# A change to a kernel

A Trainium2 kernel in raw Bass. Each change is traced through the code before it is run; then its result is given, and at the end why.

## The inputs

From the reference program:

~~~python
D_MODEL = 1024
BATCH = 1
SEQ = 256
DEPTH = 2
PLE_DIM = 256
DIFF_HEADS = 8
DIFF_HEAD_DIM = 64
DIFF_V_DIM = 2 * DIFF_HEAD_DIM
MLA_HEADS = 8
MLA_Q_RANK = 384
MLA_KV_RANK = 256
MLA_NOPE_DIM = 64
MLA_ROPE_DIM = 32
MLA_V_DIM = 64
ROPE_THETA = 10000.0
REL_BUCKETS = 32
REL_MAX_DIST = 128
DENSE_FF = 2816
N_EXPERTS = 8
TOP_K = 2
EXPERT_FF = 3584
EXPERT_BLOCK = 128
Q_BLOCK = 128
EPS = 1e-5
DEEPNORM_ALPHA = (2.0 * DEPTH) ** 0.25
DEEPNORM_BETA = (8.0 * DEPTH) ** -0.25
N_DENSE = (DEPTH + 1) // 2
N_MOE = DEPTH // 2
DIFF_Q_COLS = DIFF_HEADS * 2 * DIFF_HEAD_DIM
DIFF_K_COLS = DIFF_HEADS * 2 * DIFF_HEAD_DIM
DIFF_V_COLS = DIFF_HEADS * DIFF_V_DIM
GATE_COLS = 2 * D_MODEL
IN_SIZES = (DIFF_Q_COLS, DIFF_K_COLS, DIFF_V_COLS, MLA_Q_RANK, MLA_KV_RANK, MLA_ROPE_DIM, GATE_COLS)
IN_SPLIT_IDX = [sum(IN_SIZES[:j + 1]) for j in range(len(IN_SIZES) - 1)]
IN_COLS = sum(IN_SIZES)
GRID_W = 64
EPS_2 = 1e-6
A_HEADS = 8
A_KV_HEADS = 2
A_HEAD_DIM = 64
A_BLOCK = 128
def setup_inputs(seed=0):
    out = dict(first_inputs(seed))
    for name, value in second_inputs(seed + 1).items():
        if name != "x":
            out[name + "_2"] = value
    return out
def setup_inputs(seed=0):
    import zlib
    import numpy as np
    out = dict(_drawn_inputs(seed))
    spreads = {}
    factors = {'b_gate': 4.847,
     'diff_subln_g': 3.43,
     'mla_q_norm_g': 4.995,
     'mla_kv_norm_g': 7.088,
     'q_norm_g_2': 8.0,
     'k_norm_g_2': 8.0}
    for name, (base, spread) in spreads.items():
        noise = np.random.default_rng([zlib.crc32(name.encode()), seed]).standard_normal(out[name].shape)
        drawn = base * np.exp(spread * noise) if base else spread * noise
        out[name] = jnp.asarray(drawn.astype(out[name].dtype))
    for name, factor in factors.items():
        out[name] = (out[name] * factor).astype(out[name].dtype)
    return out
~~~

## The kernel

This version passes the check below. Parts that the changes do not touch are left out, as marked.

~~~python
import math
from contextlib import ExitStack
from dataclasses import dataclass
import concourse.bass as bass
from concourse import mybir
from concourse.alu_op_type import AluOpType as ALU
F32 = mybir.dt.float32
F32R = mybir.dt.float32r
I32 = mybir.dt.int32
I16 = mybir.dt.int16
ACT = mybir.ActivationFunctionType
AX = mybir.AxisListType
# ... lines 13 to 18 left out
ALL = slice(None)
# ... lines 20 to 41 left out
    def up(self, name, *keys, by=1):
        if name not in self.sems:
            self.sems[name] = self.new(name)
        self.n[name] = self.n.get(name, 0) + by
        for key in keys:
            self.found[key] = (self.sems[name], self.n[name])
        return self.sems[name], by
    def at(self, *key):
        if self.known is None:
            return None, 0
        return self.known[key]
    def counted(self):
        self.known, self.found, self.n = self.found, {}, {}
class Memory:
    def __init__(self, nc, ctx):
        self.nc, self.serial = nc, 0
        t = lambda name, shape, dt=F32, c=ctx, side=None: self.new(name, shape, dt, c, side)
        hl = lambda name, shape, c, side=None: (self.new(name + "h", shape, F32R, c, side),
                                                self.new(name + "l", shape, F32R, c, side))
        self.ps = [ctx.enter_context(nc.psum_tensor(f"ps{i}", [128, 1024], F32)) for i in range(4)]
# ... lines 62 to 65 left out
        self.xT = hl("xT", [128, 8, 256], ctx, "right")
        self.ident = t("ident", [128, 128])
# ... lines 68 to 140 left out
    def moe(self, t, hl, c):
        self.y1 = t("y", [128, 2, 1024], F32, c)
        with ExitStack() as c0:
            self.gate, self.mask = t("gate", [128, 2, 8], F32, c0), t("mask", [128, 2, 8], F32, c0)
# ... lines 145 to 151 stand in the diff
                self.pf1, self.pTe1, self.gE1, self.gP1 = self.ple(t, hl, c1)
                self.lgt, self.rv = t("lgt", [128, 2, 8], F32, c1), t("rv", [128, 8], F32, c1)
# ... lines 154 to 159 stand in the diff
            self.gm, self.odn = t("gm", [128, 4, 2, 512], F32, c0), t("odn", [128, 2, 8, 64], F32, c0)
            with ExitStack() as c1:
# ... lines 162 to 197 left out
        self.S = [t(f"S{k}", [128, 2, 4, 64], F32, c) for k in range(2)]
        self.u, self.dwT, self.qdT = two("u", [128, 512]), two("wT", [128, 4, 128]), two("qdT", [128, 4, 128])
        self.R, self.W, self.Q = two("R", [128, 8, 128]), two("W", [128, 2, 512]), two("Q", [128, 512])
# ... lines 201 to 206 left out
    def __init__(self, stage, x, W, form, kt, n0, w, needs=()):
        self.stage, self.x, self.form, self.kt, self.n0, self.w, self.needs = stage, x, form, kt, n0, w, needs
# ... lines 209 to 213 left out
class Plan:
    def __init__(self, a, m, lead=True):
        self.a, self.m, self.slot, self.gemms, self.order = a, m, {}, {}, []
# ... lines 217 to 239 left out
    def mixer(self, i):
        a, m = self.a, self.m
        W = a["w_in"][i]
# ... lines 243 to 247 left out
        for cb in range(2):
# ... lines 249 to 286 left out
        for cb in (2, 3, 0, 1):
            job += self.gemm(("g", i, cb), "gate", m.xT, W, "a", 8, 3744 + 512 * cb, 512, xt)
        for cb in range(2):
# ... lines 290 to 306 left out
        for cb in range(2):
# ... lines 308 to 311 left out
        for cb in range(2):
# ... lines 313 to 316 left out
    def ffn(self, i):
# ... lines 318 to 320 left out
        for cb in range(2):
# ... lines 322 to 326 left out
        if i == 0:
            o += pg[0] + pg[1]
            for cb in range(6):
                for nm, W in (("w1", a["dense_w1"][0]), ("w3", a["dense_w3"][0])):
                    o += self.gemm((nm, cb), "ffn", m.xT, W, "b", 8, 512 * cb, min(512, 2816 - 512 * cb), xt)
            for cb in range(2):
                o += self.gemm(("w2", cb), "ffn", m.hT, a["dense_w2"][0], "a", 22, 512 * cb, 512,
                               [("hT", c) for c in range(6)])
# ... lines 335 to 366 stand in the diff
        o += [("rms", f"n{l}")]
        xt = [("xT", f"n{l}", 1)]
# ... lines 369 to 393 left out
        for cb in range(2):
            o += self.gemm(("od", l, cb), "merge2", m.obT3, a["w_o_dn_2"][l], "a", 4, 512 * cb, 512, [("odT", l)])
        o += [("mdT", l, 0), ("mdT", l, 1)]
        for cb in range(2):
# ... lines 398 to 434 left out
        for cb in range(6):
# ... lines 436 to 444 left out
class Engine:
    def __init__(self, k, e):
        self.e, self.p, self.m, self.a, self.c = e, k.plan, k.m, k.a, k.counts
        self.at = k.counts.at
        self.prev, self.next_unit, self.tiles = None, 0, 2
    def up(self, name, *keys):
        sem, by = self.c.up(name, *keys)
        self.prev = (sem, self.c.n[name])
        return sem, by
# ... lines 454 to 458 left out
    def psum(self, *key):
        return self.m.ps[self.p.slot[key]]
    def run(self):
        order, j = self.p.order, 0
# ... lines 463 to 500 left out
        self.prev, self.next_unit = state
class Tensor(Engine):
# ... lines 503 to 511 left out
    def fill(self, key, *free):
        s = min((s for s in range(4) if s not in self.open), key=lambda s: self.used[s])
        self.touch(s)
        for f in self.free[s]:
            self.e.wait_ge(*self.at(*f))
        self.free[s] = free
        self.p.slot[key] = s
        return self.m.ps[s]
# ... lines 520 to 526 left out
    def do(self, step):
        what, a = step[0], step[1:]
# ... lines 529 to 580 left out
        elif what == "pT":
            self.e.wait_ge(*self.at("ld", "pf", a[0]))
            self.turned("ple", self.m.pf if a[0] == 0 else self.m.pf1, ("pT",) + a, 0, 2)
        elif what == "count":
# ... lines 585 to 592 stand in the diff
            self.scatter(*a)
        elif what == "ctr":
# ... lines 595 to 607 left out
        elif what in ("dd", "de", "kq", "gram", "qkT", "t0", "lq", "lu", "du", "s1", "s2"):
# ... lines 609 to 628 left out
        ps, (xh, xl) = self.psum(*g), G.x
# ... lines 630 to 646 left out
    def unit(self, g, j):
# ... lines 648 to 653 left out
        (xh, xl), kt, last = G.x, G.kt, j == len(G.units) - 1
# ... lines 655 to 658 left out
        ps = self.psum(*g)
# ... lines 660 to 693 left out
        else:
            tiles = reversed(range(self.tiles)) if G.form == "m" else range(2)
            if early:
# ... lines 697 to 706 left out
                tiles = ()
# ... lines 708 to 733 left out
        ps = self.fill(key, key)
# ... lines 735 to 742 left out
            self.tile("ln", self.m.hrm, tag, t, ("rms", tag, t, 0), ("rms", tag, t, 1))
        elif tag != "f1":
            self.tile("ln", self.m.x, tag, t, *([("ld", "x", t)] * 2 if tag == "x0" else [("ln", tag, t, c) for c in range(2)]))
    def tile(self, stage, src, tag, t, *ready):
        ps = self.fill(("xT", tag, t), ("xT", tag, t))
        self.awake(ps, {("n0", 0): 12, ("f20", 1): 3, ("f21", 1): 3}.get((tag, t), 0))
        for c in range(2):
            self.e.wait_ge(*self.at(*ready[c]))
            for k in range(4 * c, 4 * c + 4):
                ins = self.e.transpose(ps[:, k * 128:k * 128 + 128], src[:, t, k * 128:k * 128 + 128], self.m.ident[:, :])
            ins.then_inc(*self.up("turned_" + stage, ("full", "xT", tag, t, c)))
# ... lines 754 to 758 left out
        ps = self.fill(key, key)
# ... lines 760 to 765 left out
        e, m, key = self.e, self.m, ("far", i)
        ps = self.fill(key, ("bias", i))
# ... lines 768 to 780 left out
        e, m, ps = self.e, self.m, self.psum("far", i)
# ... lines 782 to 800 left out
        ps = self.fill(("ms", i, hp), ("ms", i, hp))
# ... lines 802 to 810 left out
        ps = self.fill(key, key)
# ... lines 812 to 818 left out
        ps = self.fill(("mp", i, hp), ("ob", i, hp))
# ... lines 820 to 832 left out
        ps = self.fill(("ds", i, h), ("ds", i, h))
# ... lines 834 to 841 left out
        ps = self.fill(("dv", i, h), ("oa", i, h))
# ... lines 843 to 849 left out
        ps = self.psum("dv", i, h)
# ... lines 851 to 856 left out
        ins = e.matmul(ps[:, 512:640], m.wT[:, b, 256:384], v(0), start=True, stop=True)
        ins.then_inc(*self.up("mm_diff", ("full", "dv", i, h)))
        self.close("dv", i, h)
    def counts(self):
# ... lines 861 to 867 stand in the diff
    def open_expert(self, g):
        G, u = self.p.gemms[g], self.p.unit[g, 0]
        ps, (xh, xl), w = self.fill(g, ("ev",) + g), G.x, G.w
# ... lines 871 to 878 left out
    def count_tokens(self):
        e, m = self.e, self.m
        ps = self.fill(("pos",), ("cnt",))
        e.wait_ge(*self.at("mask"))
        e.wait_ge(*self.at("ld", "tri"))
        e.matmul(ps[:, 0:8], m.tri[:, 0, :], m.mask[:, 0, :], start=True, stop=True)
        e.matmul(ps[:, 8:16], m.tri[:, 1, :], m.mask[:, 0, :], start=True, stop=False)
        e.matmul(ps[:, 8:16], m.tri[:, 0, :], m.mask[:, 1, :], start=False, stop=True)
# ... lines 887 to 905 stand in the diff
        for s in range(2):
            for q in range(2):
                o = s * 256 + q * 128
                ins = e.transpose(ps[:, o:o + 128], m.selg[:, q, s * 128:s * 128 + 128], m.ident[:, :])
        ins.then_inc(*self.up("turned_moe", ("full", "turn", ex)))
    def across(self, ex, cb):
        e, m = self.e, self.m
        ps = self.fill(("ac", ex, cb), ("hTe", ex, cb))
# ... lines 914 to 919 left out
    def scatter(self, ex, cb):
        e, m = self.e, self.m
        ps = self.fill(("sc", ex, cb), ("y", ex, cb))
        e.wait_ge(*self.at("selgT", ex))
        e.wait_ge(*self.at("ev", "e2", ex, cb))
# ... lines 925 to 931 left out
        key = ("ctr", l, j)
        ps = self.fill(key, key)
# ... lines 934 to 941 left out
        ps = self.fill(("gTq", l), ("gTq", l))
# ... lines 943 to 948 left out
        ps = self.fill(("gTk", l), ("gTk", l))
# ... lines 950 to 958 left out
        ps = self.fill(("gs", l, hp), ("gexp", l, hp))
# ... lines 960 to 967 left out
        ps = self.fill(("gp", l, hp), ("ob2", l, hp))
# ... lines 969 to 978 left out
        if what in ("dd", "de", "kq", "gram", "qkT"):
# ... lines 980 to 984 left out
    def delta_front(self, what, l, t=0, d=0):
        e, m = self.e, self.m
        key = (what, l, t, d) if what in ("de", "qkT") else (what, l, t) if what != "dd" else (what, l)
# ... lines 988 to 1044 left out
        key = (what,) + a
# ... lines 1046 to 1076 left out
        ps = self.fill(("u", l, step), ("u", l, step, 1))
# ... lines 1078 to 1094 left out
    def delta_scan(self, what, l, step, n):
        e, m, N = self.e, self.m, (l, step, n)
        first, S = step == 0 and n == 0, m.S[n % 2]
        rows = [slice(64 * (n ^ d), 64 * (n ^ d) + 64) for d in range(2)]
        half = lambda h: slice(64 * (h % 2), 64 * (h % 2) + 64)
# ... lines 1100 to 1129 left out
        ps = self.fill(("s2",) + N, ("S",) + N)
# ... lines 1131 to 1148 left out
def half(k):
# ... lines 1150 to 1152 left out
def bands(ps, n=2):
    return ps[:, :].rearrange("p (t n) -> p t n", t=n)
# ... lines 1155 to 1164 left out
class Scalar(Engine):
# ... lines 1166 to 1173 left out
    def high(self, stage, key, src, dst):
        self.e.wait_ge(*self.at("full", *key))
        self.e.activation(dst, src, ACT.Copy).then_inc(*self.up("hi_" + stage, ("hiT",) + key))
# ... lines 1177 to 1183 left out
    def do(self, step):
        e, m, what, a = self.e, self.m, step[0], step[1:]
# ... lines 1186 to 1236 left out
        elif what == "gates":
            c = slice(2 * a[1], 2 * a[1] + 2)
            e.wait_ge(*self.at("ev", "g", a[0], 2 * a[1] + 1))
            e.activation(m.g[:, c], m.g[:, c], ACT.Sigmoid).then_inc(*self.up("a_gate", ("gate",) + a))
# ... lines 1241 to 1248 left out
        elif what == "pT":
            dst = m.pTe if a[0] == 0 else m.pTe1
# ... lines 1251 to 1270 stand in the diff
                .then_inc(*self.up("a_moe", ("selgT", a[0])))
        elif what == "across":
# ... lines 1273 to 1275 left out
            e.activation(m.hTe[0][:, 4 * cb:4 * cb + 4, 0:n], bands(self.psum("ac", ex, cb), 4)[:, :, 0:n], ACT.Copy) \
                .then_inc(*self.up("a_moe", ("hiT", "hTe", ex, cb)))
# ... lines 1278 to 1285 left out
        elif what == "sig":
# ... lines 1287 to 1289 left out
            e.activation(m.sgd, m.cv[a[1]][:, :, :], ACT.Sigmoid).then_inc(*self.up("a_conv", ("tsg",) + a))
        elif what == "ctr":
            e.wait_ge(*self.at("full", "ctr", *a))
            e.activation(m.qkv[:, a[1]], bands(self.psum("ctr", *a)), ACT.Copy).then_inc(*self.up("a_conv", ("ctr",) + a))
# ... lines 1294 to 1311 left out
        elif what in ("dd", "de", "kq", "qkT", "t0", "lq", "du", "s2"):
# ... lines 1313 to 1330 left out
    def product(self, g, G):
# ... lines 1332 to 1340 left out
        ps = self.psum(*g)
# ... lines 1342 to 1344 left out
        if nm in ("q", "k"):
            dst = m.qT if nm == "q" else m.kT
# ... lines 1347 to 1350 left out
        elif nm in ("cq", "ck"):
            dst = m.cq if nm == "cq" else m.ck
# ... lines 1353 to 1363 left out
        elif nm == "w1":
            if g[1]:
                e.wait_ge(*self.at("ev", "w3", g[1] - 1))
            e.activation(m.sgm[:, 0:2 * G.w], ps[:, 0:2 * G.w], ACT.Sigmoid).then_inc(*self.up("a_ffn", ("sgm", g[1])))
        elif nm == "pp":
            gP = m.gP if g[1] == 0 else m.gP1
            e.activation(gP[:, :, g[2], :], bands(ps), ACT.Copy).then_inc(*self.up("a_ple", ("ev",) + g))
        elif nm == "pg":
            if g[2]:
                e.wait_ge(*self.at("py", g[1], 0))
            e.activation(m.gE[:, :, :], bands(ps), ACT.Sigmoid).then_inc(*self.up("a_ple", ("ev",) + g))
        elif nm == "pr":
            c, o = g[1], 8 if g[1] == 0 else 0
            if c == 0:
                e.activation(m.lgt[:, :, :], bands(ps)[:, :, 0:8], ACT.Copy).then_inc(*self.up("a_route", ("logits",)))
            else:
                e.wait_ge(*self.at("py", 1, c - 1))
            e.activation(m.gE1[:, :, o:THIRD], bands(ps)[:, :, o:THIRD], ACT.Sigmoid).then_inc(*self.up("a_ple", ("ev",) + g))
        elif nm == "e1":
            ex, cb = g[1:]
# ... lines 1384 to 1395 stand in the diff
            e.activation(m.cin[g[2] % 2][:, :, 2:258], bands(ps, 4), ACT.Copy).then_inc(*self.up("a_conv", ("ev",) + g))
        elif nm == "zb":
            zr, k = m.odn[:, :, :, :].rearrange("p t h n -> p t (h n)"), g[2]
            if k == 0:
                e.activation(m.bd[:, :, :], bands(ps)[:, :, 0:32], ACT.Copy).then_inc(*self.up("a_beta", ("bdv", g[1])))
# ... lines 1401 to 1404 left out
        elif nm == "gm":
            e.activation(m.gm[:, (g[2] + 2) % 4], bands(ps), ACT.Sigmoid).then_inc(*self.up("a_gate2", ("ev",) + g))
# ... lines 1407 to 1409 left out
        elif nm == "ka":
            pv = ps[:, :].rearrange("p (t h n) -> p t h n", t=2, n=64)
            e.activation(m.qk[:, :, 8:10, :], pv[:, :, 0:2, :], ACT.Copy)
            e.activation(m.va[:, :, :, :], pv[:, :, 2:4, :], ACT.Copy).then_inc(*self.up("a_grid", ("ev",) + g))
# ... lines 1414 to 1457 left out
    def heads(self, stage, key, dst, h0, hc, dk):
        self.e.wait_ge(*self.at("full", *key))
        self.e.activation(dst[:, h0:h0 + hc, :],
                          self.psum(*key)[0:dk, 0:hc * 256].rearrange("p (h n) -> p h n", h=hc), ACT.Copy) \
            .then_inc(*self.up("a_" + stage, key))
    def soft(self, stage, s, mx, sm, b, parts, ready, key, src=None):
        src = s[:, b] if src is None else src
# ... lines 1465 to 1470 left out
        ins.then_inc(*self.up("a_" + stage, key))
    def layernorm(self, tag):
# ... lines 1473 to 1477 left out
        self.root(("ln", tag, 1))
        if tag in JOINT.values():
# ... lines 1480 to 1490 stand in the diff
        if tag == "n0":
            for t in range(2):
# ... lines 1493 to 1507 left out
    def squares(self, t):
        for c in range(2):
            self.e.wait_ge(*self.at("ln", "f1", t, c))
# ... lines 1511 to 1560 left out
    def copy(self, full, key, dst, o, n, parts=0):
        src = self.psum(*full)[:, o:o + n]
# ... lines 1563 to 1565 left out
class Vector(Engine):
# ... lines 1567 to 1573 left out
    def low(self, stage, key, src, dst, sl, *keys):
        self.e.wait_ge(*self.at("hiT", *key))
        self.e.tensor_tensor(dst[1][sl], src, dst[0][sl].bitcast(F32), ALU.subtract) \
            .then_inc(*self.up("lo_" + stage, key, *keys))
    def rsqrt(self, key, dst, src, scale, eps, post=1.0):
# ... lines 1579 to 1586 left out
    def do(self, step):
        e, m, what, a = self.e, self.m, step[0], step[1:]
# ... lines 1589 to 1649 left out
        elif what == "pT":
            self.low("ple", ("pT",) + a, bands(self.psum("pT", *a), 4)[:, 0:2, :], m.pTe if a[0] == 0 else m.pTe1,
# ... lines 1652 to 1659 stand in the diff
        elif what == "route":
            self.route()
        elif what == "count":
# ... lines 1663 to 1680 stand in the diff
            self.low("moe", ("hTe", ex, cb), bands(self.psum("ac", ex, cb), 4)[:, :, 0:n], m.hTe,
                     (ALL, slice(4 * cb, 4 * cb + 4), slice(0, n)))
        elif what == "scatter" and a != (7, 1):
            yy = m.y1[:, :, 512 * a[1]:512 * a[1] + 512]
            e.wait_ge(*self.prev)
            e.wait_ge(*self.at("full", "sc", *a))
            e.tensor_tensor(yy, yy, bands(self.psum("sc", *a)), ALU.add).then_inc(*self.up("d_moe", ("y",) + a))
# ... lines 1688 to 1740 left out
        elif what in ("dd", "de", "gram", "M0", "lu", "dr", "du"):
            self.delta(what, *a)
        elif what in ("s1", "s2"):
# ... lines 1744 to 1795 left out
    def put_bias(self, i):
        e, m, ps = self.e, self.m, self.psum("far", i)
        e.wait_ge(*self.at("full", "bias", i))
        if i < 8:
            k = slice(16 * i, 16 * i + 16)
            dst = m.bias[:, :, :].rearrange("p h (a n) -> p h a n", a=3)[:, :, 0:3:2, k]
            src = bands(ps)[:, :, 0:256].rearrange("p a (n x h) -> p x h a n", x=2, h=8)
            mask = m.cmask[:, :].rearrange("p (a n) -> p a n", a=3)[:, 0:3:2, k].unsqueeze(1).broadcast_to([128, 8, 2, 16])
        else:
            k = slice(128 + 32 * (i - 8), 160 + 32 * (i - 8))
            dst = m.bias[:, :, k]
# ... lines 1807 to 1825 left out
        c1, c2 = 6.28125, 0.0019350051879882812
        c3 = 2 * math.pi - c1 - c2
        src = m.ang
# ... lines 1829 to 1848 left out
        for nm, dst, n, g, gn, o in (("cq", m.cq, 384, m.gq, "gq", 0), ("ck", m.ck, 256, m.gk, "gk", 2)):
# ... lines 1850 to 1887 left out
    def heads_out(self, stage, full, sm, ob, key):
# ... lines 1889 to 1892 left out
        for q in range(2):
            po = bands(self.psum(*full))[:, :, (1 - q) * 64:(1 - q) * 64 + 64]
            oo = ob[:, 1 - q, 128 * hp:128 * hp + 128].rearrange("p (m n) -> p m n", m=2)
            rb = sm[:, b, q::2].unsqueeze(2).broadcast_to([128, 2, 64])
# ... lines 1897 to 1953 left out
    def layernorm(self, tag):
# ... lines 1955 to 1961 left out
        for t in range(2):
# ... lines 1963 to 1968 left out
                e.tensor_tensor(yy, yy, bands(self.psum("sc", 7, 1))[:, t, :], ALU.add).then_inc(*self.up("d_moe", ("y", 7, 1)))
# ... lines 1970 to 1984 left out
            e.wait_ge(*self.at("sqrt", "ln", tag, t))
            e.reciprocal(r, r).then_inc(*self.up("d_ln"))
            e.wait_ge(*self.prev)
            for c in range(2):
                k = slice(512 * c, 512 * c + 512)
                e.scalar_tensor_tensor(x[:, t, k], y[:, t, k], r, b[:, k], ALU.mult, ALU.add) \
                    .then_inc(*self.up("d_ln", ("ln", tag, t), ("ln", tag, t, c)))
# ... lines 1992 to 1997 left out
    def add_tile(self, g, t):
        e, m = self.e, self.m
        xx, ps = (m.y0 if g[0] == "w2" else m.x)[:, t, 512:1024], bands(self.psum(*g))[:, t, :]
        e.wait_ge(*self.at("full", *g, t))
        keys = [("ev",) + g + (t,)] + ([("ev",) + g] if t else [])
        if g[0] == "wo":
# ... lines 2004 to 2014 stand in the diff
        if g in JOINT:
            return
        if nm in ("q", "k", "v", "cq", "ck", "uq", "ukv", "pp", "pr", "e2", "dc", "gm", "qa", "ka"):
            return
        ps = self.psum(*g)
# ... lines 2020 to 2029 left out
        if nm == "g":
            for t in range(2):
                e.wait_ge(*self.at("ld", "g", *g[1:], t))
# ... lines 2033 to 2037 left out
        elif nm in ("bd", "od"):
            dst, gate = (m.m, m.g) if nm == "bd" else (m.md, m.gm)
# ... lines 2040 to 2055 left out
        elif nm in ("wo2", "dn"):
# ... lines 2057 to 2082 left out
            e.tensor_tensor(hh, bands(ps)[:, 0:self.tiles, :], hh, ALU.mult).then_inc(*self.up("d_moe", ("ev",) + g))
# ... lines 2084 to 2087 left out
            e.tensor_tensor(hh, bands(ps)[:, 0:self.tiles, :], hh, ALU.mult).then_inc(*self.up("d_moe", ("ev",) + g))
# ... lines 2089 to 2108 left out
    def rank(self):
        e, m = self.e, self.m
        e.wait_ge(*self.at("logits"))
        e.wait_ge(*self.at("ld", "rv"))
        rb = m.rv[:, :].unsqueeze(1).broadcast_to([128, 2, 8])
        wide = lambda x_: x_.unsqueeze(2).broadcast_to([128, 2, 8])
        for s in range(2):
            e.tensor_reduce(m.mm[:, s, :], m.lgt[:, :, :], AX.X, ALU.max).then_inc(*self.up("d_route"))
            e.wait_ge(*self.prev)
            e.tensor_tensor(m.ky[:, :, :], m.lgt[:, :, :], wide(m.mm[:, s, :]), ALU.is_equal).then_inc(*self.up("d_route"))
            e.wait_ge(*self.prev)
            e.tensor_tensor(m.ky[:, :, :], m.ky[:, :, :], rb, ALU.mult).then_inc(*self.up("d_route"))
            e.wait_ge(*self.prev)
            e.tensor_reduce(m.kx[:, :], m.ky[:, :, :], AX.X, ALU.max).then_inc(*self.up("d_route"))
            e.wait_ge(*self.prev)
            e.tensor_tensor(m.oh[:, s, :, :], rb, wide(m.kx[:, :]), ALU.is_equal).then_inc(*self.up("d_route"))
            e.wait_ge(*self.prev)
            if s == 0:
                e.scalar_tensor_tensor(m.lgt[:, :, :], m.oh[:, 0, :, :], -3.0e38, m.lgt[:, :, :], ALU.mult, ALU.add) \
                    .then_inc(*self.up("d_route"))
# ... lines 2129 to 2146 stand in the diff
        e.wait_ge(*self.prev)
        e.tensor_tensor(m.gate[:, :, :], m.oh[:, 0, :, :], m.oh[:, 1, :, :], ALU.add).then_inc(*self.up("d_route", ("routed",)))
    def count_tokens(self):
        e, m = self.e, self.m
        e.wait_ge(*self.at("full", "pos"))
        ps = self.psum("pos")
        e.tensor_copy(m.cnt[:, :], ps[0:1, 16:24])
        e.tensor_copy(m.pos[:, :, :], ps[:, 0:16].rearrange("p (t n) -> p t n", t=2)).then_inc(*self.up("d_route", ("cnt",)))
# ... lines 2155 to 2176 stand in the diff
    def rms(self, tag):
        e, m = self.e, self.m
# ... lines 2179 to 2190 left out
    def rms_tile(self, tag, t):
# ... lines 2192 to 2196 left out
        e.reciprocal(r, r).then_inc(*self.up("d_root"))
# ... lines 2198 to 2204 left out
    def head_norm(self, sem, key, x3, n, g, sq, o, scale, post, done, first=()):
# ... lines 2206 to 2351 left out
        before = (l, step, 0) if n else (l, 0, 1)
# ... lines 2353 to 2369 left out
        ps = self.psum("s2", *N)
# ... lines 2371 to 2419 left out
class Pool(Engine):
# ... lines 2421 to 2423 left out
    def load(self, key, dst, src):
        n = len(self.landed)
        if n >= NLOAD:
            self.e.wait_ge(*self.landed[n - NLOAD])
        name = f"load{n % NLOAD}"
        self.e.dma_start(dst, src).then_inc(*self.c.up(name, ("ld",) + key, by=16))
        self.landed.append((self.c.sems[name], self.c.n[name]))
    def rows(self, key, dst, src, n):
# ... lines 2432 to 2443 left out
    def do(self, step):
        e, m, w, what, a = self.e, self.m, self.a, step[0], step[1:]
# ... lines 2446 to 2467 left out
        elif what == "mT" and a[1] == 1:
            i = a[0]
            e.wait_ge(*self.at("full", "mT", i, 1))
            self.load(("pf", i), (m.pf if i == 0 else m.pf1)[:, :, :], w["p"][i].rearrange("a (t p) d -> p (a t) d", p=128))
# ... lines 2472 to 2487 stand in the diff
            e.wait_ge(*self.at("full", "e2", 7, 1))
            self.rows(("gn", "n0"), m.gn[:, :], w["norm_mix_g_2"][0:1, :], 1024)
# ... lines 2490 to 2496 left out
        elif what == "cstart":
            l = a[0]
            e.wait_ge(*self.at("xT", f"n{l}", 1))
# ... lines 2500 to 2523 left out
        elif what == "zn":
# ... lines 2525 to 2527 left out
            e.wait_ge(*self.at("ld", "ng", l))
# ... lines 2529 to 2537 left out
        elif what == "kd":
# ... lines 2539 to 2542 left out
            e.tensor_tensor(heads(m.kd[d][:, :]), heads(m.qkv[:, 1, t, :]),
                            m.dsm[:, 2, t, 8 * d:8 * d + 8].unsqueeze(2).broadcast_to([128, 8, 64]), ALU.mult) \
                .then_inc(*self.up("p_delta", ("kd",) + a))
        elif what == "fstart":
# ... lines 2547 to 2552 stand in the diff
        self.rows(("gk", i), m.gk[:, :], w["mla_kv_norm_g"][i:i + 1, :], 256)
    def delta_decayed(self, l, t, d):
# ... lines 2555 to 2576 left out
class Sync(Engine):
# ... lines 2578 to 2580 left out
    def run(self):
# ... lines 2582 to 2586 left out
        for u, (_, _, kc, _, w) in enumerate(p.units):
# ... lines 2588 to 2591 left out
            e.dma_start(m.raw[u % NRAW][:, 0:kc * w], src).then_inc(*self.c.up(f"raw{u % NRAW}", ("raw", u), by=16))
        e.wait_ge(*self.at("ev", "dn", 1, 0))
        for t in range(2):
            e.wait_ge(*self.at("ev", "dn", 1, 1, t))
            e.dma_start(self.out[0, t * 128:t * 128 + 128, :], m.x[:, t, :]).then_inc(*self.c.up("result", ("result",), by=16))
# ... lines 2597 to 2604 left out
def program(nc, a, out):
    with ExitStack() as ctx:
        m = Memory(nc, ctx)
# ... lines 2608 to 2613 stand in the diff
        k.counts.counted()
        block = ctx.enter_context(nc.Block())
        @block.sync
# ... lines 2617 to 2631 left out
def laid_out(units):
    import numpy as np
    rows = [W[k0 * 128:(k0 + kc) * 128, n0:n0 + w].reshape(kc, 128, w).transpose(1, 0, 2).reshape(-1)
# ... lines 2635 to 2643 left out
def constants():
# ... lines 2645 to 2651 left out
    pos = np.arange(256)
    row, col = (pos // 64).astype(f), (pos % 64).astype(f)
# ... lines 2654 to 2657 left out
    for low in (True, False):
# ... lines 2659 to 2667 left out
    step = np.tile(np.eye(32) - np.eye(32, k=1), (1, 4)).astype(f)
    own = np.zeros((128, 5), f)
    own[:, 0:4] = np.arange(128)[:, None] // 32 == np.arange(4)[None, :]
# ... lines 2671 to 2676 stand in the diff
    import numpy as np
    arrays, a = {}, {}
    again = {"positions_q": np.asarray(inputs["positions"]).reshape(2, 128).T,
# ... lines 2680 to 2700 left out
~~~

## The check

Each version is built for the chip and then run in the instruction-level simulator with its race detector on. The run must end, and the outputs must be finite and agree with the reference within bounds. A version can fail by a data race, a semaphore race, a deadlock, NaN or inf, wrong values, a read of memory that it has not written, or a refusal by the build. The simulator fills memory that was never written with NaN and refuses most reads of bytes that still belong to an earlier tile. The race detector takes semaphore waits and drains, with what follows from them, as order. Queue order serves between TensorE's matmuls and transposes, except in the row-tile case below; on another engine it does not order a compute instruction's write after an earlier compute instruction's read, whatever the distance. It also counts as data races, when nothing orders them, two engines on one PSUM bank and 32-partition quadrant, reads included; two matmuls from different row tiles of one tiling mode into one bank and quadrant; and two Pool instructions in which different Q7 cores both read or both write the same 16 partitions, the cores being counted from each operand's start partition. A wait on an engine's compute instruction covers its earlier compute instructions. Most reads of SBUF or PSUM bytes last written under another tensor's name are refused, padding included.

## Change 1, to the kernel above

~~~diff
--- before.py
+++ after.py
@@ -145,7 +145,10 @@
             self.pos, self.cnt = t("pos", [128, 2, 8], F32, c0), t("cnt", [1, 8], I32, c0)
             with ExitStack() as c1:
                 self.fg1, self.fb1 = t("fg", [128, 1024], F32, c1), t("fb", [128, 1024], F32, c1)
-            self.xs, self.iota = hl("xs", [128, 2, 1024], c0), t("iota", [128, 256], I16, c0)
+            self.xg, self.yg = t("xg", [128, 2, 1024], F32, c0), t("yg", [128, 2, 1024], F32, c0)
+            self.iota, self.idx = t("iota", [128, 256], I16, c0), t("idx", [128, 2], I32, c0)
+            self.row, self.gz = t("row", [128, 2, 2], I32, c0), t("gz", [128, 2, 2], F32, c0)
+            self.tokf, self.tok = t("tokf", [128, 2, 2], F32, c0), t("tok", [128, 2, 2], F32R, c0)
             self.sel, self.selg = t("sel", [128, 2, 256], F32R, c0), t("selg", [128, 2, 256], F32, c0)
             self.selgT = t("selgT", [128, 2, 256], F32, c0)
             with ExitStack() as c1:
@@ -154,6 +157,8 @@
                 self.ky, self.oh = t("ky", [128, 2, 8], F32, c1), t("oh", [128, 2, 2, 8], F32, c1)
                 self.mm, self.kx = t("mm", [128, 2, 2], F32, c1), t("kx", [128, 2], F32, c1)
                 self.g12, self.tri = t("g12", [128, 3, 2], F32, c1), t("tri", [128, 2, 128], F32, c1)
+                self.ri, self.rf = t("ri", [128, 4, 8], F32, c1), t("rf", [128, 3, 2], F32, c1)
+                self.off7 = t("off7", [128, 2, 2], F32, c1)
             self.hTe, self.hb = hl("hTe", [128, 28, 256], c0), t("hb", [128, 2, 2, 512], F32, c0)
     def second(self, t, hl, c):
         with ExitStack() as c0:
@@ -335,32 +340,39 @@
         else:
             W = a["w_route_gate"]
             pr = [self.gemm(("pr", c), "route", m.xT, W, "a", 8, THIRD * c, THIRD, xt) for c in range(3)]
-            o += [("rows",)] + pr[0] + [("rank",)] + pr[1][0:1] + [("count",)] + pr[1][1:2] + [("route",)] + pr[2][0:1]
-            o += [("counts",)] + pr[2][1:2] + [("gather", 0)]
+            o += [("rows",)] + pr[0] + [("rank",)] + pr[1][0:1] + [("count",), ("select", 0)] + pr[1][1:2]
+            o += [("index", 0), ("places",), ("route",)] + pr[2][0:1] + [("counts",)] + pr[2][1:2] + [("lift", 0)]
             self.moe()
         o += [("ln", f"f{i}")]
     def moe(self):
         a, m, o = self.a, self.m, self.order
         for ex in range(8):
             W1, W3, W2 = a["expert_w1"][0, ex], a["expert_w3"][0, ex], a["expert_w2"][0, ex]
-            xg = [("xg", ex, half, d0) for half in range(2) for d0 in (0, 4)]
+            xg = [("xT", f"e{ex}", 0)]
             o += [("gains",)] if ex == 7 else []
-            o += [("begin", ex), ("turn", ex)]
+            o += [("begin", ex), ("upper", ex)] + ([("turn", ex)] if ex == 7 else [])
             for cb in range(7):
                 o += self.gemm(("e1", ex, cb), "moe", m.xT, W1, "m", 8, 512 * cb, 512, xg)
                 if cb > 0:
                     o += [("across", ex, cb - 1)]
                 o += self.gemm(("e3", ex, cb), "moe", m.xT, W3, "m", 8, 512 * cb, 512, xg)
-                if cb == 5 and ex < 7:
+                if cb == 1 and ex < 7:
                     o += [("select", ex + 1)]
+                if cb == 2 and ex < 7:
+                    o += [("index", ex + 1)]
+                if ex == 7 and cb in (1, 3):
+                    o += [("fetch", cb // 2)]
+                if ex == 7 and cb in (2, 4):
+                    o += [("combine", cb // 2 - 1)]
             if ex < 7:
-                o += [("gather", ex + 1), ("across", ex, 6)]
+                o += [("lift", ex + 1), ("across", ex, 6)]
             e2 = [self.gemm(("e2", ex, cb), "moe", m.hTe, W2, "m", 28, 512 * cb, 512, [("hTe", ex, c) for c in range(7)])
                   for cb in range(2)]
-            n = 3 if ex == 7 else 7
-            if ex == 7:
-                o += e2[0][0:1] + [("across", 7, 6)]
-            o += e2[0][ex == 7:] + e2[1][0:n] + [("scatter", ex, 0)] + e2[1][n:] + [("scatter", ex, 1), ("finish", ex)]
+            if ex < 7:
+                o += e2[0] + e2[1] + [("finish", ex)]
+            else:
+                o += e2[0][0:1] + [("across", 7, 6)] + e2[0][1:] + e2[1][0:3] + [("scatter", 7, 0)] + e2[1][3:]
+                o += [("scatter", 7, 1), ("finish", 7)]
     def mixer2(self, l):
         a, m, o = self.a, self.m, self.order
         W = a["w_in_2"][l]
@@ -585,8 +597,13 @@
             self.count_tokens()
         elif what == "counts":
             self.counts()
-        elif what == "gather":
-            self.gather(*a)
+        elif what == "index":
+            self.index(*a)
+        elif what == "lift":
+            ex = a[0]
+            self.tile("moe", self.m.xg, f"e{ex}", 0, ("xg", ex, 0), ("xg", ex, 0))
+        elif what == "upper":
+            self.upper(*a)
         elif what == "across":
             self.across(*a)
         elif what == "scatter":
@@ -861,7 +878,8 @@
         self.e.wait_ge(*self.at("cnt"))
         self.count = [self.e.value_load(self.m.cnt[0:1, ex:ex + 1], min_val=0, max_val=256) for ex in range(8)]
     def expert(self, ex, j0, j1):
-        self.turn(ex)
+        if ex == 7:
+            self.turn(ex)
         self.opened = ("e1", ex, 0)
         self.open_expert(self.opened)
         super().expert(ex, j0, j1)
@@ -887,19 +905,29 @@
         e.matmul(ps[0:1, 16:24], m.tri[:, 1, 0:1], m.mask[:, 0, :], start=True, stop=False)
         ins = e.matmul(ps[0:1, 16:24], m.tri[:, 1, 0:1], m.mask[:, 1, :], start=False, stop=True)
         ins.then_inc(*self.up("mm_route", ("full", "pos")))
-    def gather(self, ex):
-        e, m = self.e, self.m
+    def index(self, ex):
+        e, m, key = self.e, self.m, ("idx", ex)
+        ps = self.fill(key, key)
         e.wait_ge(*self.at("sel", ex))
-        for half in range(2):
-            for d0 in (0, 4):
-                key = ("xg", ex, half, d0)
-                ps = self.fill(key, key)
-                for d in range(4):
-                    for q in range(2):
-                        ins = e.matmul(ps[:, d * 256:d * 256 + 256],
-                                       m.xs[half][:, q, (d0 + d) * 128:(d0 + d + 1) * 128], m.sel[:, q, :],
-                                       start=(q == 0), stop=(q == 1))
-                ins.then_inc(*self.up("mm_moe", ("full",) + key))
+        if ex == 0:
+            e.wait_ge(*self.at("tok"))
+        for h in range(2):
+            for q in range(2):
+                ins = e.matmul(ps[:, 2 * h:2 * h + 2], m.sel[:, q, 128 * h:128 * h + 128], m.tok[:, q, :], start=(q == 0), stop=(q == 1))
+        ins.then_inc(*self.up("mm_route", ("full",) + key))
+    def upper(self, ex):
+        e, m, tag = self.e, self.m, f"u{ex}"
+        ps = self.fill(("xT", tag, 1), ("xT", tag, 1))
+        if self.tiles == 1:
+            for c in range(2):
+                e.nop().then_inc(*self.up("turned_upper", ("full", "xT", tag, 1, c)))
+            return
+        e.wait_ge(*self.at("xg", ex, 1))
+        for c in range(2):
+            for k in range(4 * c, 4 * c + 4):
+                ins = e.transpose(ps[:, k * 128:k * 128 + 128], m.xg[:, 1, k * 128:k * 128 + 128], m.ident[:, :])
+            ins.then_inc(*self.up("turned_upper", ("full", "xT", tag, 1, c)))
+        e.wait_ge(*self.at("xT", tag, 1))
     def turn(self, ex):
         e, m = self.e, self.m
         ps = self.fill(("turn", ex), ("selgT", ex))
@@ -1251,20 +1279,18 @@
             self.high("ple", ("pT",) + a, bands(self.psum("pT", *a), 4)[:, 0:2, :], dst[0][:, :, :])
         elif what == "route":
             e.wait_ge(*self.at("g12"))
-            e.activation(m.g12[:, 0, :], m.g12[:, 0, :], ACT.Exp).then_inc(*self.up("a_route", ("gexp",)))
-        elif what == "rows":
-            for t in range(2):
-                e.wait_ge(*self.at("ln", "m1", t))
-            e.activation(m.xs[0][:, :, :], m.x[:, :, :], ACT.Copy).then_inc(*self.up("a_route", ("xsh",)))
+            e.activation(m.g12[:, 1:3, :], m.g12[:, 1:3, :], ACT.Sigmoid).then_inc(*self.up("a_route", ("g12s",)))
         elif what == "counts":
             e.wait_ge(*self.at("cnt"))
             self.count = [e.value_load(m.cnt[0:1, ex:ex + 1], min_val=0, max_val=256) for ex in range(8)]
-        elif what == "gather":
-            for d0 in (0, 4):
-                key = ("xg", a[0], 0, d0)
-                e.wait_ge(*self.at("full", *key))
-                e.activation(m.xT[0][:, d0:d0 + 4, :], bands(self.psum(*key), 4), ACT.Copy) \
-                    .then_inc(*self.up("a_moe", key))
+        elif what == "lift":
+            self.tile_high(f"e{a[0]}", 0)
+        elif what == "upper":
+            if self.tiles == 2:
+                self.tile_high(f"u{a[0]}", 1, "upper")
+            else:
+                for c in range(2):
+                    e.nop().then_inc(*self.up("hi_upper", ("hiT", "xT", f"u{a[0]}", 1, c)))
         elif what == "turn":
             e.wait_ge(*self.at("full", "turn", a[0]))
             e.activation(m.selgT[:, :, :], bands(self.psum("turn", a[0]), 4)[:, 0:2, :], ACT.Copy) \
@@ -1384,12 +1410,17 @@
             if cb > 1:
                 e.wait_ge(*self.at("full", "ac", ex, cb - 2))
             elif ex:
-                e.wait_ge(*self.at("full", "sc", ex - 1, cb))
+                e.wait_ge(*self.at("stored", ex - 1, cb))
             e.activation(m.hb[:, cb % 2, 0:self.tiles, :], bands(ps)[:, 0:self.tiles, :], ACT.Sigmoid) \
                 .then_inc(*self.up("a_moe", ("hbs", ex, cb)))
         elif nm == "e2":
-            e.activation(m.hb[:, g[2], 0:self.tiles, :], bands(ps)[:, 0:self.tiles, :], ACT.Copy) \
-                .then_inc(*self.up("a_moe", ("ev",) + g))
+            ex, cb, n = g[1], g[2], self.tiles
+            e.activation(m.hb[:, cb, 0:n, :], bands(ps)[:, 0:n, :], ACT.Copy).then_inc(*self.up("a_moe", ("ev",) + g))
+            if ex < 7:
+                rows = self.a["yd"][256 * ex:256 * ex + 128 * n, 512 * cb:512 * cb + 512].rearrange("(s p) n -> p s n", p=128)
+                e.wait_ge(*self.prev)
+                e.wait_ge(*self.at("ld", "blank", ex))
+                e.dma_start(rows, m.hb[:, cb, 0:n, :]).then_inc(*self.c.up(f"stored{cb}", ("stored", ex, cb), by=16))
         elif nm == "dc":
             if g[2] == 2:
                 e.wait_ge(*self.at("tap", g[1], 0))
@@ -1480,11 +1511,11 @@
             self.more()
         if tag != "f1":
             self.tile_high(tag, 1)
-    def tile_high(self, tag, t):
+    def tile_high(self, tag, t, stage="ln"):
         ps = bands(self.psum("xT", tag, t), 8)
         for c in range(2):
             k = slice(4 * c, 4 * c + 4)
-            self.high("ln", ("xT", tag, t, c), ps[:, k, :], self.m.xT[0][:, k, t * 128:t * 128 + 128])
+            self.high(stage, ("xT", tag, t, c), ps[:, k, :], self.m.xT[0][:, k, t * 128:t * 128 + 128])
     def rms(self, tag):
         l = int(tag[-1])
         g = ("dn", l - 1) if tag[0] == "n" else ("wo2", l)
@@ -1652,8 +1683,6 @@
                      (ALL, ALL, ALL))
         elif what == "bog":
             self.branch_gate(("bo", a[0], 1))
-        elif what == "rows":
-            self.rows_low()
         elif what == "rank":
             self.rank()
             self.gated(0)
@@ -1663,18 +1692,32 @@
             self.count_tokens()
         elif what == "counts":
             self.gated(1)
-            self.select(0)
         elif what == "select":
             self.select(a[0])
-        elif what == "gather":
+        elif what == "index":
+            ex = a[0]
+            if ex:
+                for h in range(2):
+                    e.wait_ge(*self.at("xg", ex - 1, h))
+            e.wait_ge(*self.at("full", "idx", ex))
+            e.tensor_copy(m.idx[:, :], self.psum("idx", ex)[:, 0:4:2]).then_inc(*self.up("d_moe", ("idx", ex)))
+        elif what == "places":
+            self.places()
+        elif what == "lift":
             if a[0] == 0:
                 self.gated(2)
-            for d0 in (0, 4):
-                key = ("xg", a[0], 1, d0)
-                e.wait_ge(*self.at("full", *key))
-                e.tensor_copy(m.xT[1][:, d0:d0 + 4, :], bands(self.psum(*key), 4)).then_inc(*self.up("d_moe", key))
+            self.tile_low(f"e{a[0]}", 0)
             if a[0] == 0:
                 self.counts()
+        elif what == "upper":
+            if self.tiles == 2:
+                self.tile_low(f"u{a[0]}", 1, "upper")
+            else:
+                for c in range(2):
+                    tag = f"u{a[0]}"
+                    e.nop().then_inc(*self.up("lo_upper", ("xT", tag, 1, c), *([("xT", tag, 1)] if c else [])))
+        elif what == "combine":
+            self.combine(*a)
         elif what == "across":
             ex, cb = a
             n = 128 * self.tiles
@@ -2004,11 +2047,11 @@
             e.scalar_tensor_tensor(xx, xx, ALPHA, ps, ALU.mult, ALU.add).then_inc(*self.up("d_x", *keys))
         else:
             e.tensor_tensor(xx, xx, ps, ALU.add).then_inc(*self.up("d_x", *keys))
-    def tile_low(self, tag, t):
+    def tile_low(self, tag, t, stage="ln"):
         ps = bands(self.psum("xT", tag, t), 8)
         for c in range(2):
             k = slice(4 * c, 4 * c + 4)
-            self.low("ln", ("xT", tag, t, c), ps[:, k, :], self.m.xT, (ALL, k, slice(t * 128, t * 128 + 128)),
+            self.low(stage, ("xT", tag, t, c), ps[:, k, :], self.m.xT, (ALL, k, slice(t * 128, t * 128 + 128)),
                      *([("xT", tag, t)] if c else []))
     def product(self, g, G):
         e, m, nm = self.e, self.m, g[0]
@@ -2129,18 +2172,47 @@
                 e.wait_ge(*self.prev)
         e.tensor_tensor(m.mask[:, :, :], m.oh[:, 0, :, :], m.oh[:, 1, :, :], ALU.add) \
             .then_inc(*self.up("d_route", ("mask",)))
-        e.tensor_tensor(m.g12[:, 0, :], m.mm[:, 1, :], m.mm[:, 0, :], ALU.subtract) \
-            .then_inc(*self.up("d_route", ("g12",)))
+        for s in range(2):
+            ins = e.tensor_tensor(m.g12[:, 1 + s, :], m.mm[:, s, :], m.mm[:, 1 - s, :], ALU.subtract)
+        ins.then_inc(*self.up("d_route", ("g12",)))
+        e.wait_ge(*self.at("ld", "tok"))
+        e.tensor_copy(m.tok[:, :, :], m.tokf[:, :, :]).then_inc(*self.up("d_route", ("tok",)))
+    def places(self):
+        e, m = self.e, self.m
+        rb = m.rv[:, :].unsqueeze(1).broadcast_to([128, 2, 8])
+        ri, pair = m.ri[:, :, :].rearrange("p (s t) n -> p s t n", s=2), m.rf[:, 0:2, :]
+        last = m.oh[:, :, :, 7]
+        e.wait_ge(*self.prev)
+        e.scalar_tensor_tensor(m.ky[:, :, :], rb, -256.0, m.pos[:, :, :], ALU.mult, ALU.add).then_inc(*self.up("d_route"))
+        e.wait_ge(*self.prev)
+        for s in range(2):
+            ins = e.tensor_tensor(ri[:, s], m.oh[:, s, :, :], m.ky[:, :, :], ALU.mult)
+        ins.then_inc(*self.up("d_route"))
+        e.wait_ge(*self.prev)
+        e.reduce_sum(pair, ri, AX.X).then_inc(*self.up("d_route"))
+        e.wait_ge(*self.prev)
+        e.tensor_tensor(m.rf[:, 2, :], m.rf[:, 1, :], m.rf[:, 0, :], ALU.subtract)
+        e.tensor_scalar(m.off7[:, :, :], last, -1.0, 1.0, ALU.mult, ALU.add).then_inc(*self.up("d_route"))
+        e.wait_ge(*self.prev)
+        e.tensor_tensor(m.ri[:, 0, 0:2], last[:, 0, :], m.rf[:, 2, :], ALU.mult)
+        e.tensor_tensor(m.ri[:, 0, 2:4], last[:, 1, :], m.rf[:, 2, :], ALU.mult).then_inc(*self.up("d_route"))
+        e.wait_ge(*self.prev)
+        e.tensor_tensor(m.rf[:, 0, :], m.rf[:, 0, :], m.ri[:, 0, 0:2], ALU.add)
+        e.tensor_tensor(m.rf[:, 1, :], m.rf[:, 1, :], m.ri[:, 0, 2:4], ALU.subtract).then_inc(*self.up("d_route"))
+        e.wait_ge(*self.prev)
+        e.tensor_scalar(m.row[:, :, :], pair, 2048.0, None, ALU.add).then_inc(*self.up("d_route", ("row",)))
+    def combine(self, t):
+        e, m, y = self.e, self.m, self.m.y1[:, t, :]
+        for s in range(2):
+            e.wait_ge(*self.at("yg", t, s))
+            e.wait_ge(*self.prev)
+            e.scalar_tensor_tensor(y, m.yg[:, s, :], m.gz[:, s, t:t + 1], y, ALU.mult, ALU.add) \
+                .then_inc(*self.up("d_moe", ("combined", t)))
     def route(self):
         e, m = self.e, self.m
         wide = lambda x_: x_.unsqueeze(2).broadcast_to([128, 2, 8])
-        e.wait_ge(*self.at("gexp"))
-        e.tensor_scalar(m.g12[:, 1, :], m.g12[:, 0, :], 1.0, None, ALU.add).then_inc(*self.up("d_route"))
-        e.wait_ge(*self.prev)
-        e.reciprocal(m.g12[:, 1, :], m.g12[:, 1, :]).then_inc(*self.up("d_route"))
-        e.wait_ge(*self.prev)
-        e.tensor_tensor(m.g12[:, 2, :], m.g12[:, 0, :], m.g12[:, 1, :], ALU.mult).then_inc(*self.up("d_route"))
-        e.wait_ge(*self.prev)
+        e.wait_ge(*self.at("g12s"))
+        e.tensor_tensor(m.gz[:, :, :], m.g12[:, 1:3, :], m.off7[:, :, :], ALU.mult)
         for s in range(2):
             ins = e.tensor_tensor(m.oh[:, s, :, :], m.oh[:, s, :, :], wide(m.g12[:, 1 + s, :]), ALU.mult)
         ins.then_inc(*self.up("d_route"))
@@ -2155,22 +2227,17 @@
     def counts(self):
         self.e.wait_ge(*self.at("cnt"))
         self.count = [self.e.value_load(self.m.cnt[0:1, ex:ex + 1], min_val=0, max_val=256) for ex in range(8)]
-    def rows_low(self):
-        e, m = self.e, self.m
-        e.wait_ge(*self.at("xsh"))
-        e.tensor_tensor(m.xs[1][:, :, :], m.x[:, :, :], m.xs[0][:, :, :].bitcast(F32), ALU.subtract) \
-            .then_inc(*self.up("d_route"))
     def select(self, ex):
         e, m = self.e, self.m
         if ex == 0:
             e.wait_ge(*self.prev)
             e.wait_ge(*self.at("ld", "iota"))
         else:
-            e.wait_ge(*self.at("full", "turn", ex - 1))
-            e.wait_ge(*self.at("full", "xg", ex - 1, 1, 4))
+            e.wait_ge(*self.at("full", "idx", ex - 1))
         for t in range(2):
-            e.tensor_scalar(m.selg[:, t, :], m.iota[:, :], m.pos[:, t, ex:ex + 1], m.gate[:, t, ex:ex + 1], ALU.is_equal,
-                            ALU.mult)
+            if ex == 7:
+                e.tensor_scalar(m.selg[:, t, :], m.iota[:, :], m.pos[:, t, ex:ex + 1], m.gate[:, t, ex:ex + 1], ALU.is_equal,
+                                ALU.mult)
             ins = e.tensor_scalar(m.sel[:, t, :], m.iota[:, :], m.pos[:, t, ex:ex + 1], m.mask[:, t, ex:ex + 1],
                                   ALU.is_equal, ALU.mult)
         ins.then_inc(*self.up("d_moe", ("sel", ex)))
@@ -2472,16 +2539,48 @@
             if i == 0:
                 self.rows(("fg", 0), m.fg[:, :], w["ln_ffn_g"][0:1, :], 1024)
                 self.rows(("fb", 0), m.fb[:, :], w["ln_ffn_b"][0:1, :], 1024)
+                for ex in range(8):
+                    blank = w["yd"][256 * ex:256 * ex + 256, :].rearrange("(p s) n -> p (s n)", p=128)
+                    self.load(("blank", ex), blank, w["c_blank"])
             else:
                 self.rows(("rv",), m.rv[:, :], w["c_rev"], 8)
                 self.load(("tri",), m.tri[:, :, :], w["c_tri"])
                 self.rows(("iota",), m.iota[:, :], w["c_iota"], 256)
+                self.load(("tok",), m.tokf[:, :, :], w["c_tok"])
         elif what == "ln" and a[0] == "f0":
             e.wait_ge(*self.at("ln", "f0", 1))
             self.latent_rows(1)
+        elif what == "rows":
+            for t in range(2):
+                e.wait_ge(*self.at("ln", "m1", t))
+                self.load(("xd", t), w["xd"][128 * t:128 * t + 128, :], m.x[:, t, :])
+        elif what == "index":
+            ex = a[0]
+            e.wait_ge(*self.at("idx", ex))
+            if ex == 0:
+                for t in range(2):
+                    e.wait_ge(*self.at("ld", "xd", t))
+            else:
+                e.wait_ge(*self.at("full", "xT", f"e{ex - 1}", 0, 1))
+                e.wait_ge(*self.at("full", "xT", f"u{ex - 1}", 1, 1))
+            for h in range(2):
+                self.taken(f"xg{h}", ("xg", ex, h), m.xg[:, h, :], w["xd"], m.idx[:, h:h + 1])
+        elif what == "fetch":
+            t = a[0]
+            if t:
+                e.wait_ge(*self.at("combined", 0))
+            else:
+                e.wait_ge(*self.at("row"))
+                e.wait_ge(*self.at("ld", "blank", 7))
+                for cb in range(2):
+                    e.wait_ge(*self.at("stored", 6, cb))
+            for s in range(2):
+                self.taken(f"yg{s}", ("yg", t, s), m.yg[:, s, :], w["yd"], m.row[:, s, t:t + 1])
         elif what == "gains":
-            for half in range(2):
-                e.wait_ge(*self.at("xg", 7, half, 4))
+            e.wait_ge(*self.at("full", "xT", "e7", 0, 1))
+            e.wait_ge(*self.at("full", "xT", "u7", 1, 1))
+            for h in range(2):
+                e.wait_ge(*self.at("xg", 7, h))
             self.rows(("fg", 1), m.fg1[:, :], w["ln_ffn_g"][1:2, :], 1024)
             self.rows(("fb", 1), m.fb1[:, :], w["ln_ffn_b"][1:2, :], 1024)
         elif what == "rms" and a[0] == "n0":
@@ -2547,6 +2646,9 @@
             l = a[0]
             e.wait_ge(*self.at("xT", f"f2{l}", 1))
             self.load(("cwf", l), m.cwf[:, :, :], w["ffn_conv_w_2"][l])
+    def taken(self, name, key, dst, src, index):
+        self.e.indirect_dma_start(dst, None, src, bass.IndirectOffsetOnAxis(ap=index, axis=0)) \
+            .then_inc(*self.c.up(name, key, by=16))
     def latent_rows(self, i):
         m, w = self.m, self.a
         self.rows(("gq", i), m.gq[:, :], w["mla_q_norm_g"][i:i + 1, :], 384)
@@ -2608,6 +2710,8 @@
         plan = Plan(a, m)
         size = sum(128 * kc * w for _, _, kc, _, w in plan.units)
         a["units"] = nc.dram_tensor("in_units_dram", (size,), F32, kind="ExternalInput").ap()
+        a["xd"] = nc.dram_tensor("rows_x", (256, 1024), F32, kind="Internal").ap()
+        a["yd"] = nc.dram_tensor("rows_y", (2048, 1024), F32, kind="Internal").ap()
         k = Kernel(plan, m, a, out, Counts(lambda n: ctx.enter_context(nc.semaphore(n))))
         for engine in (Tensor, Scalar, Vector, Pool, Sync):
             engine(k, Dry()).run()
@@ -2671,6 +2775,7 @@
     own[:, 4] = np.tile([-2] + thresholds()[1:], 4)
     return {"c_step": step, "c_own": own, "c_ident": np.eye(128, dtype=f), "c_invf": invf[None], "c_cmask": cm,
             "c_rev": np.arange(8, 0, -1).astype(f)[None], "c_grid": np.ascontiguousarray(grid),
+            "c_blank": np.zeros((128, 2048), f), "c_tok": np.stack([np.stack([np.arange(128) + 128 * t] * 2, 1) for t in range(2)], 1).astype(f),
             "c_tri": np.ascontiguousarray(tri), "c_iota": np.arange(256, dtype=np.int16)[None],
             "c_dn": np.ascontiguousarray(dn)}
 def prepare(nc, inputs):
~~~

### Trace

1. The hunks, in order.
   - Memory: `xs` goes. New in c0: `xg`, `yg` [128,2,1024], `idx`, `row`, `gz`, `tokf`, `tok`. New in c1: `ri`, `rf`, `off7`.
   - Plan: the steps become `select 0`, `index`, `places`, `lift`, `upper`, `fetch`, `combine`. `turn` and `scatter` stay only for expert 7.
   - Tensor: `gather` becomes `index` (4 small matmuls), `lift` and `upper` (transposes).
   - Scalar: Sigmoid on `g12[1:3]`, high halves, `hb` stored by DMA to `yd`, semaphores `stored0/1`.
   - Vector: index copy, low halves, `places`, `combine`, new `route`, `select` without `selg` except at 7.
   - Pool: blank fill of `yd`, `xd` store, indirect gathers (`xg0/1`, `yg0/1`), new waits in `gains`.
   - Two Internal DRAM tensors and two constants.

2. Index values. `m.sel[:, q, 128h:+128]` is stationary [tokens, slots] and `tok[:, q, :]` moving [128,2]; columns 2h and 2h+1 receive the token number. `c_tok` gives token p+128t twice, at most 255. `start` at h=1 clears the bank's bits after h=0 has finished its pair, and the Trainium skill (PSUM) says that clears bits, not data. The copy takes columns 0 and 2 into int32. Empty slots give 0, a legal row of `xd`.

3. Who writes first? `tokf` is loaded by Pool; Vector waits `("ld","tok")` and writes `tok`; Tensor waits `tok`, and `sel`. `select(0)` now runs straight after `count`, with `wait_ge(*self.prev)` on the `cnt` increment, which follows `pos`, and `mask` is older. `xd` is stored after `("ln","m1",t)` and Pool waits `("ld","xd",t)` before gather 0.

4. Gather buffers. At expert 1, Vector waits `("xg",0,0)` and `("xg",0,1)` before rewriting `idx`, so old offsets are no longer read. Pool then waits `("idx",1)`, `("full","xT","e0",0,1)` and `("full","xT","u0",1,1)` before refilling `xg`. Both halves have landed through the idx chain, so `xg0` and `xg1` each have one transfer in flight. Experts 4 and 7 follow the same lines.

5. Does the one-tile path break an order? Tensor's `upper` then issues two `nop`s on `turned_upper` and does not read `xg[:,1]`. A nop is no completion signal, as the Trainium skill (PSUM) warns. Only the upper half leans on it: half 0 is covered by the `e{ex}` transposes, and half 1 has no reader then. In the two-tile path Tensor ends with `wait_ge(("xT",tag,1))`, so a later nop cannot overtake an outstanding increment of these three semaphores. Both paths raise each by 2.

6. `xT` rewrite. `lift(ex+1)` is after `e3` cb 6 on Tensor; its transposes complete after those matmuls by the TensorE order, and Scalar and Vector wait on them. `e2` reads `hTe`. `upper` comes later still. Scalar's c=0 read and Tensor's c=1 write are columns 0-511 and 512-1023, different banks. `e1` needs `("xT","e{ex}",0)`; the second tile follows `upper` on Tensor.

7. Can a fill of `upper` wait on `turn`'s slot at expert 7, while Scalar does `upper` before `turn`? Tensor fills turn, then e1, then upper; `fill` takes the least recently used closed slot among four. Turn and e1 are the two newest, so upper gets an older slot, whose release belongs to expert 6. Closed.

8. Route phase. Scalar's pr 2 waits `py 1 1`, which is gated(1) in Vector's `counts`, after index 0, places and route. Route waits `g12s`, which Scalar issues earlier. Index 0 needs Tensor's `index`, placed after pr 1. Slots pr0, pos, pr1, idx make four, and pr2 takes pr0's. No cycle.

9. `places`. `c_rev` is 8-n: -256(8-n)+pos, reduced under the one-hot, plus 2048, gives 256n+pos. For n=0 pos=5: 5; n=6 pos=0: 1536. For a token with expert 7 in s=0, rf0 += rf1-rf0 picks the other row; in s=1, rf1 -= rf1-rf0 does likewise. Both cannot be 7. `off7` makes that gain 0. Each dependent pair has a `prev` wait. `oh` is scaled only later, in `route`. Sigmoid of mm0-mm1 and of its negative are the two old gains.

10. Stores. Scalar waits `prev` (its own copy) and `("ld","blank",ex)`, then stores n tiles of `hb[:, cb]` at row 256ex. The next writer, e1 of ex+1, waits `("stored",ex,cb)`, so each stored semaphore has one DMA in flight: 16, 32, up to 112 at expert 6. Fetch waits both at 112 and `blank 7`. Rows fetched have pos below the count, so they are stored in either path.

11. `combine`. Fetch 0 at cb 1, combine 0 at cb 2, fetch 1 at cb 3 after `("combined",0)`, whose last increment is s=1's; combine 1 at cb 4. Each in-place `y` update waits `prev`, which by cb 2 comes from products rather than a nop. Scatter 7 adds later, also after `prev`.

12. Overlay. `fg1` and `fb1` are 4 KiB each over `xg`'s 8 KiB. `gains` waits the e7 and u7 transposes and both xg 7 landings. It precedes `begin 7` on Pool, but gather 7 was issued during expert 6, so Tensor can proceed. `ri`, `rf` and `off7` lie under `hTe`; `across` of expert 0 comes after Vector's later products. `row` and `gz` are in c0.

13. Space and left-out lines. 16 KiB of `xs` is replaced by 16 KiB plus under 300 bytes. `tokf` is loaded early, beside `iota`; which mixer tensor lies there is in the omitted lines, as is how `run` takes Pool through an expert body. Neither shows a fault in the printed lines.

14. Weighing. No fault is established. The riskiest new access is the reuse of `xg` and `idx` by the next gather, closed by Vector's `("xg", ex - 1, h)` waits and Pool's two transpose waits. The forecast is a pass, with doubt left for the omitted overlay and branch code.

Verdict before the run: it passes the check (chance of passing: 77 in 100).

### Result

The version passed the check. It also gave the right result on a Trainium2 chip.

## Why change 1 passed

A near version failed with a data race:

~~~text
RaceCondition: Single-core race (core 0)
WRITE(fb_106) without proper synchronization with prior op WRITE(xg_107) that updates xg1 to 128, but this WRITE only waited on xg1 >= 112. Both are SDMA packets (numbered per (queue, engine) ring, over the whole run, in the order their producers registered them): prior is packets on SWDGE queue 0 (qPoolDynamic) engines 0,1,2,3,4,5,6,7,8,9,10,11,12,13,14,15 (#66 on engine 0); current is packets on SWDGE queue 0 (qPoolDynamic) engines 0,1,2,3,4,5,6,7,8,9,10,11,12,13,14,15 (#68 on engine 0): same ring (engine 0), but no packet from #66 up to (not including) #68 carries DMB or WB, and a bit on th [cut]
[cut]
~~~

From that version to this one:

~~~diff
--- before.py
+++ after.py
@@ -1420,4 +1420,5 @@
                 rows = self.a["yd"][256 * ex:256 * ex + 128 * n, 512 * cb:512 * cb + 512].rearrange("(s p) n -> p s n", p=128)
                 e.wait_ge(*self.prev)
+                e.wait_ge(*self.at("ld", "blank", ex))
                 e.dma_start(rows, m.hb[:, cb, 0:n, :]).then_inc(*self.c.up(f"stored{cb}", ("stored", ex, cb), by=16))
         elif nm == "dc":
@@ -2539,4 +2540,7 @@
                 self.rows(("fg", 0), m.fg[:, :], w["ln_ffn_g"][0:1, :], 1024)
                 self.rows(("fb", 0), m.fb[:, :], w["ln_ffn_b"][0:1, :], 1024)
+                for ex in range(8):
+                    blank = w["yd"][256 * ex:256 * ex + 256, :].rearrange("(p s) n -> p (s n)", p=128)
+                    self.load(("blank", ex), blank, w["c_blank"])
             else:
                 self.rows(("rv",), m.rv[:, :], w["c_rev"], 8)
@@ -2568,4 +2572,5 @@
             else:
                 e.wait_ge(*self.at("row"))
+                e.wait_ge(*self.at("ld", "blank", 7))
                 for cb in range(2):
                     e.wait_ge(*self.at("stored", 6, cb))
@@ -2575,4 +2580,6 @@
             e.wait_ge(*self.at("full", "xT", "e7", 0, 1))
             e.wait_ge(*self.at("full", "xT", "u7", 1, 1))
+            for h in range(2):
+                e.wait_ge(*self.at("xg", 7, h))
             self.rows(("fg", 1), m.fg1[:, :], w["ln_ffn_g"][1:2, :], 1024)
             self.rows(("fb", 1), m.fb1[:, :], w["ln_ffn_b"][1:2, :], 1024)
@@ -2769,5 +2776,5 @@
     return {"c_step": step, "c_own": own, "c_ident": np.eye(128, dtype=f), "c_invf": invf[None], "c_cmask": cm,
             "c_rev": np.arange(8, 0, -1).astype(f)[None], "c_grid": np.ascontiguousarray(grid),
-            "c_tok": np.stack([np.stack([np.arange(128) + 128 * t] * 2, 1) for t in range(2)], 1).astype(f),
+            "c_blank": np.zeros((128, 2048), f), "c_tok": np.stack([np.stack([np.arange(128) + 128 * t] * 2, 1) for t in range(2)], 1).astype(f),
             "c_tri": np.ascontiguousarray(tri), "c_iota": np.arange(256, dtype=np.int16)[None],
             "c_dn": np.ascontiguousarray(dn)}
~~~

The place most easily broken is the reuse of `xg` by the `gains` loads. `fg1` and `fb1` (4 KiB each per partition) are released just before `xg` (8 KiB) is allocated, so `fb1` falls on half 1, as the message's pair `fb_106` and `xg_107` confirms.

The near version's `gains` waited only for the e7 and u7 transposes. When expert 7 runs with one tile, `upper` returns early: its two `e.nop()` increments raise `("full","xT","u7",1,c)` without Tensor ever waiting for `("xg",7,1)`. That key then proves nothing about the second gather. The strongest order left came from Vector's `("xg", ex - 1, h)` wait before index 7, which is expert 6: seven gathers of 16, so 112. The eighth gather brings `xg1` to 128. The message says exactly this: updates to 128, waited on 112.

This version adds `e.wait_ge(*self.at("xg", 7, h))` for both halves, which holds on either path. The rule that decides is in the Trainium skill (DMA) and the message alike: with no wait between them, a DMA's write is not ordered after an earlier DMA's write even on one ring, and a wait for the full completion count shows that the data landed. A late gather could therefore overwrite `fb1` on a chip; no chip run of that near version is shown.

The trace in hindsight. Step 12 decided it: it names the overlay of `fg1` and `fb1` on `xg` and lists "both xg 7 landings" among the waits of `gains`. It does not say why the u7 key is insufficient, although step 5 had found that the one-tile path issues nops and never reads half 1; joining the two gives the near version's race. Step 14 ranked the next gather as riskiest, while the near version failed at the `gains` loads. Steps 7 and 8 lean on left-out slot bookkeeping and on `gated`, and step 13 leaves the place of `tokf` and the branch code open; the passing check settles those for the simulated run, and the chip run gave the right result too.

To carry over. When a conditional path signals a key with a nop instead of the work, check every waiter on that key that uses it to mean a DMA has landed, above all a load that reuses the gather's buffer, and look for a wait on the DMA's own full count.
